# A change to a kernel

A Trainium2 kernel in Tile. Each change is traced through the code before it is run; then its result is given, and at the end why.

## The inputs

From the reference program:

~~~python
D_MODEL = 1024
BATCH = 1
SEQ = 256
DEPTH = 1
SB_HEADS = 8
SB_HEAD_DIM = 64
SB_WIDTH = SB_HEADS * SB_HEAD_DIM
DIFF_HEADS = 4
DIFF_HEAD_DIM = 64
DIFF_V_DIM = 2 * DIFF_HEAD_DIM
DIFF_QK_WIDTH = DIFF_HEADS * 2 * DIFF_HEAD_DIM
DIFF_V_WIDTH = DIFF_HEADS * DIFF_V_DIM
N_BRANCHES = 2
IN_WIDTH = 3 * SB_WIDTH + 2 * DIFF_QK_WIDTH + DIFF_V_WIDTH + N_BRANCHES * D_MODEL
Q_BLOCK = 128
N_EXPERTS = 32
TOP_K = 4
D_EXPERT = D_MODEL
SWIGLU_LIMIT = 7.0
SWIGLU_ALPHA = 1.702
RMS_EPS = 1e-6
N_MOD = 6
kernel_name = 'hybrid_sb_diffattn_moe_block'
_drawn_inputs = setup_inputs
def setup_inputs(seed: int = 0) -> dict:
    key = jax.random.key(seed)
    ks = jax.random.split(key, 24)
    D = D_MODEL
    L = DEPTH
    def nrm(k, shape, std):
        return jax.random.normal(k, shape, jnp.float32) * std
    return {
        'x': nrm(ks[0], (BATCH, SEQ, D), 1.0),
        'c': nrm(ks[1], (BATCH, D), 1.0),
        'w_mod': nrm(ks[2], (L, D, N_MOD * D), 0.5 * D ** -0.5),
        'b_mod': nrm(ks[3], (L, N_MOD * D), 0.01),
        'g_pre_mix': 1.0 + nrm(ks[4], (L, D), 0.05),
        'g_post_mix': 1.0 + nrm(ks[5], (L, D), 0.05),
        'w_in': nrm(ks[6], (L, D, IN_WIDTH), D ** -0.5),
        'lambda_q1': nrm(ks[7], (L, DIFF_HEAD_DIM), 0.1),
        'lambda_k1': nrm(ks[8], (L, DIFF_HEAD_DIM), 0.1),
        'lambda_q2': nrm(ks[9], (L, DIFF_HEAD_DIM), 0.1),
        'lambda_k2': nrm(ks[10], (L, DIFF_HEAD_DIM), 0.1),
        'g_subln': 1.0 + nrm(ks[11], (L, DIFF_V_DIM), 0.05),
        'w_branch_sb': nrm(ks[12], (L, SB_WIDTH, D), SB_WIDTH ** -0.5),
        'w_branch_diff': nrm(ks[13], (L, DIFF_V_WIDTH, D), DIFF_V_WIDTH ** -0.5),
        'w_out': nrm(ks[14], (L, D, D), D ** -0.5),
        'g_pre_ffn': 1.0 + nrm(ks[15], (L, D), 0.05),
        'g_post_ffn': 1.0 + nrm(ks[16], (L, D), 0.05),
        'w_router': nrm(ks[17], (L, D, N_EXPERTS), D ** -0.5),
        'b_router': nrm(ks[18], (L, N_EXPERTS), 0.01),
        'w_gate_up': nrm(ks[19], (L, N_EXPERTS, D, 2 * D_EXPERT), D ** -0.5),
        'b_gate_up': nrm(ks[20], (L, N_EXPERTS, 2 * D_EXPERT), 0.01),
        'w_down': nrm(ks[21], (L, N_EXPERTS, D_EXPERT, D), D_EXPERT ** -0.5),
        'b_down': nrm(ks[22], (L, N_EXPERTS, D), 0.01),
    }
def setup_inputs(seed=0):
    import zlib
    import numpy as np
    out = dict(_drawn_inputs(seed))
    spreads = {}
    factors = {'lambda_k1': 200.0,
     'lambda_q2': 8.0,
     'lambda_k2': 8.0,
     'g_post_ffn': 4.062,
     'b_router': 2.814,
     'b_gate_up': 8.0,
     'b_down': 8.0,
     'lambda_q1': 64.0}
    for name, (base, spread) in spreads.items():
        noise = np.random.default_rng([zlib.crc32(name.encode()), seed]).standard_normal(out[name].shape)
        drawn = base * np.exp(spread * noise) if base else spread * noise
        out[name] = __import__('jax').numpy.asarray(drawn.astype(out[name].dtype))
    for name, factor in factors.items():
        out[name] = (out[name] * factor).astype(out[name].dtype)
    return out
~~~

## The kernel

This version passes the check below. Parts that the changes do not touch are left out, as marked.

~~~python
from contextlib import ExitStack
import concourse.bass as bass
import concourse.tile as tile
from concourse import mybir
from concourse._compat import with_exitstack
FT = mybir.dt.float32
FR = mybir.dt.float32r
I32 = mybir.dt.int32
U32 = mybir.dt.uint32
AF = mybir.ActivationFunctionType
OP = mybir.AluOpType
AX = mybir.AxisListType
PSUM = bass.MemoryType.PSUM
D = 1024
S = 256
NK = D // 128
E = 32
TOPK = 4
EPS = 1e-6
LAM_INIT = 0.2
N_SPLIT = 2
EXP_LN = "natural_log_exp_and_others"
N_LATE = 6
CHUNKS = ((64, 32), (96, 32), (128, 64), (192, 64))
class Slots:
    def __init__(self, nc):
        self.nc = nc
        self.items = []
        self.queue = {}
        self.gone = set()
        self.pools = {}
        self.tiles = {}
        self.issued = 0
    def occupant(self, name, slot):
        self.queue.setdefault(slot, []).append(name)
    def add(self, src, shape, slot, pieces=1):
        self.items.append((src, shape, slot, pieces))
        self.occupant(len(self.items) - 1, slot)
        return len(self.items) - 1
    def ready(self, name, slot):
        q = self.queue[slot]
        at = q.index(name)
        return slot in self.pools and all(o in self.gone for o in q[:at])
    def pump(self):
        while self.issued < len(self.items):
# ... lines 46 to 48 left out
            t = self.pools[slot].tile([128] + list(shape), FT, name=f"w{slot}", tag=f"w{slot}")
# ... lines 50 to 56 left out
    def again(self, i, slot):
        src, shape, _, _ = self.items[i]
        self.tiles[i] = self.pools[slot].tile([128] + list(shape), FT, name=f"w{slot}", tag=f"w{slot}")
        self.nc.sync.dma_start(self.tiles[i], src)
    def data(self, name, slot, shape, dt=FT):
        assert self.ready(name, slot), name
        return self.pools[slot].tile(shape, dt, name=name, tag=f"w{slot}")
    def done(self, *names):
        self.gone.update(names)
        self.pump()
    def get(self, i):
        return self.tiles[i]
@with_exitstack
def hybrid_layer(ctx: ExitStack, tc: tile.TileContext, x, c, w_mod, b_mod, g_pre_mix, g_post_mix,
                 w_in, lambda_q1, lambda_k1, lambda_q2, lambda_k2, g_subln, w_branch_sb,
                 w_branch_diff, w_out, g_pre_ffn, g_post_ffn, w_router, b_router, w_gate_up,
                 b_gate_up, w_down, b_down, out):
    nc = tc.nc
    mm = nc.tensor.matmul
    W = Slots(nc)
    def rows_of(src, q, n):
        return src[q * n * 128:(q + 1) * n * 128].rearrange("(k p) f -> p k f", p=128)
    def mod_item(g, q, slot):
        c0, width = MODS[g]
        n = 4096 // width
        i_mod.setdefault(g, []).append(W.add(rows_of(w_mod[0, :, c0:c0 + width], q, n), (n, width), slot,
                                             2 if g in "ac" and q == 1 else 1))
    MODS = {"c": (1024, 1024), "a": (0, 1024), "g": (2048, 1024), "h": (3072, 1024), "s": (4096, 1024), "f": (5120, 1024)}
    i_mod, i_win = {}, []
# ... lines 86 to 90 left out
    for g in range(11):
        if g in mods_at:
            mod_item(*mods_at[g], 1 if g % 2 or g > 9 else 3)
        if g < 10:
            i_win.append(W.add(w_in[0, :, g * 512:(g + 1) * 512].rearrange("(k p) f -> p k f", p=128), (8, 512),
                               win_slot[g], 4 if g < 2 else 1))
        if g == 0:
            for q in range(2):
                mod_item("a", q, 2 + q)
    for name, slot in (("sb", 4), ("df", 5), ("gt", 6), ("yT", 7)):
        W.occupant(name, slot)
    i_br = [W.add([w[0, :, c0:c0 + 512].rearrange("(k p) f -> p k f", p=128) for w in (w_branch_sb, w_branch_diff)],
                  (8, 512), slot) for c0, slot in ((0, 4), (512, 2))]
    i_out = [W.add(rows_of(w_out[0], q, 4), (4, D), slot) for q, slot in ((0, 0), (1, 5))]
    i_moe = len(W.items)
    order = [3, 1, 4, 2, 6, 7, 0, 5, 8, 9]
    def moe_slot():
        return order[(len(W.items) - i_moe) % len(order)]
    i_gu, i_dn = {}, {}
    def gu_items(j):
        i_gu[j] = [W.add(rows_of(w_gate_up[0, j], q, 2), (2, 2048), moe_slot()) for q in range(4)]
    def dn_items(j):
        i_dn[j] = [W.add(rows_of(w_down[0, j], q, 4), (4, D), moe_slot(), (2, 4)[q] if j == E - 1 else 1)
                   for q in range(2)]
    for j in range(E):
        if 0 < j < E - 1:
            gu_items(j)
            dn_items(j - 1)
        elif j == 0:
            gu_items(j)
        else:
            dn_items(j - 1)
            gu_items(j)
            dn_items(j)
    early = ctx.enter_context(tc.tile_pool(name="early", bufs=1))
    for slot in range(8):
        W.pools[slot] = early
    keep = ctx.enter_context(tc.tile_pool(name="keep", bufs=1))
    small = ctx.enter_context(tc.tile_pool(name="small", bufs=2))
    nc.scalar.preload_act_table_set(EXP_LN)
    rows = keep.tile([89, 128], FT, name="rows")
    xt = keep.tile([128, 2, D], FT, name="xt")
    r0 = 0
    cuts = {}
    for name, src in (("c", c), ("b_mod", b_mod), ("g_pre_mix", g_pre_mix), ("g_post_mix", g_post_mix),
                      ("g_pre_ffn", g_pre_ffn), ("g_post_ffn", g_post_ffn), ("g_subln", g_subln)):
        n = src.shape[1] // 128
        nc.sync.dma_start(rows[r0:r0 + n, :], src.rearrange("o (r p) -> (o r) p", p=128))
        if name == "c":
            nc.sync.dma_start(xt, x[0].rearrange("(t p) d -> p t d", p=128))
        cuts[name] = r0
        r0 += n
    W.pump()
    ident = keep.tile([128, 128], FT, name="ident")
# ... lines 145 to 147 left out
    ones = keep.tile([128, 128], FT, name="ones")
    nc.vector.memset(ones, 1.0)
    eps = keep.tile([128, 1], FT, name="eps")
    nc.vector.memset(eps, EPS)
    iota = keep.tile([128, S], FT, name="iota")
    nc.gpsimd.iota(iota, pattern=[[1, S]], base=1, channel_multiplier=0, allow_small_or_imprecise_dtypes=True)
    cols = keep.tile([128, 89], FT, name="cols")
    modc = keep.tile([128, 48], FT, name="modc")
    af = keep.tile([128, NK], FT, name="af")
    bcol = keep.tile([128, E * 16], FT, name="bcol")
    br = keep.tile([128, E], FT, name="br")
    nc.gpsimd.dma_start(br, bass.AP(tensor=b_router.tensor, offset=b_router.offset, ap=[[0, 128], [1, E]]))
    ggf = keep.tile([128, NK], FT, name="ggf")
    comb = keep.tile([128, 2, E], FT, name="comb")
    rank = keep.tile([128, 2, E], FT, name="rank")
    cnt = keep.tile([1, 2, E + 1], I32, name="cnt")
    rs = keep.tile([128, 2], FT, name="rs")
    m8 = keep.tile([128, 2, 8], FT, name="m8")
    oh = keep.tile([128, 2, TOPK, E], FT, name="oh")
    msk = keep.tile([128, 2, E], FT, name="msk")
    def col(name, n=NK):
        return cols[:, cuts[name]:cuts[name] + n]
    state_act = {}
    def rstd_of(ssum, n, name, w=1):
        r = small.tile([128, w], FT, name=name + "_r")
        nc.scalar.activation(r, ssum, AF.Ln, bias=eps, scale=1.0 / n)
        state_act["exp"] = nc.scalar.activation(r, r, AF.Exp, scale=-0.5)
        return r
    class Mod:
        def __init__(self, g, psp, sbp, mtag, ptag, stag):
            self.g, self.psp, self.sbp, self.ptag, self.stag = g, psp, sbp, ptag, stag
            self.c0, self.width = MODS[g]
            self.w = self.width // 4
            self.ps = psp.tile([128, self.w], FT, name="ps_mod", tag=mtag)
        def step(self, q):
            n = 4096 // self.width
            wt = W.get(i_mod[self.g][q])
            for kk in range(n):
                k = q * n + kk
                for s in range(4):
                    mm(self.ps[32 * s:32 * s + 32, :], cact[:, k, :], wt[:, kk, self.w * s:self.w * (s + 1)],
                       start=(k == 0), stop=(k == NK - 1), skip_group_check=True)
            W.done(i_mod[self.g][q])
        def spread(self, k):
            wt = W.get(i_mod[self.g][k // 4])[:, k % 4, :]
            if k == 0:
                self.acc = self.sbp.tile([128, self.width], FT, name="mod_acc", tag="macc", bufs=1)
                nc.vector.tensor_scalar(self.acc, wt, sg[:, k:k + 1], None, op0=OP.mult)
            else:
                nc.vector.scalar_tensor_tensor(self.acc, wt, sg[:, k:k + 1], self.acc, op0=OP.mult, op1=OP.add)
            if k % 4 == 3:
                W.done(i_mod[self.g][k // 4])
        def gather_spread(self):
            for s in range(4):
                mm(self.ps[32 * s:32 * s + 32, :], ones[:, :32], self.acc[:, self.w * s:self.w * (s + 1)],
                   start=True, stop=True, skip_group_check=True)
            self.finish()
        def finish(self):
            rw = self.sbp.tile([128, self.w], FT, name="mod_rows", tag=self.stag)
            nc.vector.tensor_copy(rw, self.ps)
            nj = self.w // 128
            pt = self.psp.tile([128, nj, 128], FT, name="ps_modt", tag=self.ptag)
# ... lines 210 to 217 left out
    def mod(m):
        return modc[:, 8 * m:8 * m + 8]
    def bcast_row(dst, colt, psp, ptag):
        for h in range(2):
            pb = psp.tile([128, 4, 128], FT, name="ps_bc", tag=ptag)
            for j in range(4):
                k = 4 * h + j
                nc.tensor.transpose(pb[:, j, :], colt[:, k:k + 1].to_broadcast([128, 128]), ident)
            nc.vector.tensor_copy(dst[h], pb.rearrange("p a b -> p (a b)"))
    left = ExitStack()
    mq = left.enter_context(tc.tile_pool(name="mixl", bufs=1))
    def close_left():
        left.close()
        W.pools[8] = W.pools[9] = ctx.enter_context(tc.tile_pool(name="late", bufs=1))
        W.pump()
    with tc.tile_pool(name="mix", bufs=1, side="right") as mp, \
            tc.tile_pool(name="work", bufs=3, side="right") as wk, \
            tc.tile_pool(name="psp", bufs=3, space=PSUM) as psp, tc.tile_pool(name="psa", bufs=4, space=PSUM) as psa, \
            tc.tile_pool(name="psm", bufs=1, space=PSUM) as psm:
        def proj_ps(shape, name):
            return psp.tile(shape, FT, name=name, tag="p")
        def att_ps(shape, name):
            return psa.tile(shape, FT, name=name, tag="a")
        def wk3(shape, name, dt=FT):
            return wk.tile(shape, dt, name=name, tag="tc", bufs=3)
        cact = mp.tile([128, NK, 32], FT, name="cact")
        wra = mp.tile([128, NK, E], FT, name="wra")
        cst = mp.tile([128, E], FT, name="cst")
        sumi = mp.tile([128, E], FT, name="sumi")
        nc.vector.tensor_reduce(sumi, ident.rearrange("p (s e) -> p e s", e=E), AX.X, OP.add)
        wr = mp.tile([128, NK, E], FT, name="wr")
        nc.gpsimd.dma_start(wr, w_router[0].rearrange("(k p) e -> p k e", p=128))
        nuinc = mp.tile([128, 128], FT, name="nuinc")
# ... lines 251 to 253 left out
        ustr = mp.tile([128, 128], FT, name="ustr")
        nc.gpsimd.tensor_tensor(ustr, ones, nuinc, op=OP.add)
        nones = mp.tile([128, 128], FT, name="nones")
        nc.vector.memset(nones, -1.0)
        dist = mp.tile([128, 384], FT, name="dist")
# ... lines 259 to 265 left out
        lv = mp.tile([128, 4, 64], FT, name="lv")
# ... lines 267 to 269 left out
        for t in range(2):
            ss = small.tile([128, 1], FT, name="ss")
# ... lines 272 to 275 left out
        for k2 in range(4):
# ... lines 277 to 281 left out
            pys.append(py)
        W.done("y1")
        pc = psm.tile([128, 128], FT, name="ps_c", tag="m")
        nc.tensor.transpose(pc[:, :89], rows, ident[:89, :89])
        nc.vector.tensor_copy(cols, pc[:, :89])
        sg = mp.tile([128, NK], FT, name="sg")
# ... lines 288 to 292 left out
        def all_steps(g):
            m = Mod(g, psm, wk, "m", "m", "tc")
            for q in range(2):
                m.step(q)
            m.finish()
        am = mp.tile([128, NK], FT, name="am")
        hT = mq.tile([128, 2, NK, S], FR, name="hT", tag="hT")
        def make_h(bias):
            for k in range(NK):
                hx = wk3([128, S], "hx")
                if bias:
                    nc.scalar.activation(hx, pys[k // 2][:, k % 2, :], AF.Identity, bias=mod(0)[:, k:k + 1],
                                         scale=am[:, k:k + 1])
                else:
                    nc.scalar.activation(hx, pys[k // 2][:, k % 2, :], AF.Copy, scale=am[:, k:k + 1])
                nc.vector.tensor_copy(hT[:, 0, k, :], hx)
                state_act["h"] = nc.vector.tensor_tensor(hT[:, 1, k, :], hx, hT[:, 0, k, :].bitcast(FT),
                                                         op=OP.subtract)
        all_steps("c")
        nc.vector.scalar_tensor_tensor(am, mod(1), 1.0, col("g_pre_mix"), op0=OP.add, op1=OP.mult)
        make_h(False)
        def shift_share(w):
            sh = wk3([128, NK, 32], "sh")
            nc.vector.tensor_copy(sh, mod(0)[:, :, None].to_broadcast([128, NK, 32]))
            pb = psm.tile([128, 128], FT, name="ps_sh", tag="m")
# ... lines 318 to 323 left out
            pt = psm.tile([128, 128], FT, name="ps_sht", tag="m")
            nc.tensor.transpose(pt, rw, ident)
            share = mp.tile([128, 4], FT, name="share")
            nc.vector.tensor_copy(share, pt[:, 0:128:32])
            return share
        def split(w):
            hi = mq.tile(list(w.shape), FR, name="whi", tag="wh", bufs=N_SPLIT)
            lo = mq.tile(list(w.shape), FR, name="wlo", tag="wl", bufs=N_SPLIT)
            nc.scalar.copy(hi, w)
            nc.vector.tensor_tensor(lo, w, hi.bitcast(FT), op=OP.subtract)
            return hi, lo
        def passes(w_pair, x_pair):
            return ((w_pair[0], x_pair[0]), (w_pair[0], x_pair[1]), (w_pair[1], x_pair[0]))
# ... lines 337 to 341 left out
        def split_ahead(n):
            while state["next"] < len(quarters) and len(ready) < n:
                kind, g, q = quarters[state["next"]]
                item = {"win": i_win, "br": i_br, "out": i_out}[kind][g]
# ... lines 346 to 350 left out
                elif kind == "br":
                    w = wt[:, 4 * q[0]:4 * q[0] + 4, 256 * q[1]:256 * q[1] + 256]
                else:
                    w = wt[:, q // 2 * 2:q // 2 * 2 + 2, 512 * (q % 2):512 * (q % 2) + 512]
                ready.append(split(w))
                state["next"] += 1
                if q in (3, (1, 1)) and item != i_win[0]:
                    W.done(item)
        def next_quarter():
            split_ahead(N_SPLIT)
            return ready.pop(0)
        banks = {}
        def unit_T(g, q, evac, stack=None):
            if q == 0:
                banks[g] = [proj_ps([128, 2, S], "ps_p") for _ in range(2)]
            wp = next_quarter()
            if g == 0 and q == 3:
                stack.enter_context(tc.issue_after(state_act["mod"].ins))
            for f in range(4):
                ps = banks[g][f // 2]
                for kk in range(2):
                    k = 2 * q + kk
                    for i, (w, a) in enumerate(passes(wp, (0, 1))):
                        mm(ps[:, f % 2, :], w[:, kk, f * 128:(f + 1) * 128], hT[:, a, k, :],
                           start=(k == 0 and i == 0 and f % 2 == 0), stop=(k == NK - 1 and i == 2),
                           skip_group_check=True)
                if q == 3 and f % 2 and evac:
                    evac(f - 1, ps)
        def unit_V(g, q, dst):
# ... lines 380 to 382 left out
            for t in range(2):
                ps = banks[g][t]
                for kk in range(2):
                    k = 2 * q + kk
                    for i, (w, a) in enumerate(passes(wp, (0, 1))):
                        mm(ps, hT[:, a, k, t * 128:(t + 1) * 128], w[:, kk, :],
                           start=(k == 0 and i == 0), stop=(k == NK - 1 and i == 2), skip_group_check=True)
                if q == 3:
                    nc.vector.tensor_copy(dst[:, t, :], ps)
        def to(dst, scale=None):
            def evac(f0, ps):
                if f0:
                    nc.vector.tensor_scalar(dst[:, f0:f0 + 2, :], ps, scale or 1.0, None, op0=OP.mult)
                else:
                    nc.scalar.activation(dst[:, f0:f0 + 2, :], ps, AF.Copy, scale=scale or 1.0)
            return evac
        data = {}
        def unit(u):
            g, q = divmod(u, 4)
            if g == 0 and q == 0:
                sb = W.data("sb", 4, [128, 3, 4, S])
                data["sb"] = (sb[:, 0], sb[:, 1], sb[:, 2].rearrange("p (t a) s -> p t (a s)", t=2))
            if g == 3 and q == 0:
                df = W.data("df", 5, [128, 3, 4, S])
                data["df"] = (df[:, 0], df[:, 1], df[:, 2].rearrange("p (t a) s -> p t (a s)", t=2))
                yT = W.data("yT", 7, [128, 2, 2, 4, S], FR)
                data["ys"] = (yT[:, 0, 0], yT[:, 0, 1])
                data["yd"] = (yT[:, 1, 0], yT[:, 1, 1])
            if g == 6 and q == 0:
                data["gt"] = W.data("gt", 6, [128, 16, S])
            if g < 6:
                d = data["sb" if g < 3 else "df"][g % 3]
                if u < 4:
                    with ExitStack() as stack:
                        unit_T(g, q, None, stack)
                    if u == 2:
                        all_steps("a")
                    if u == 3:
                        share = shift_share(W.get(i_win[0]))
                        W.done(i_win[0])
                        make_h(True)
                        for f in range(4):
# ... lines 425 to 433 left out
        def diagonal(t):
            dg = t.rearrange("p (a b) -> p a b", b=128)[:, 0:3:2, :]
            nc.gpsimd.affine_select(out=dg, in_=dg, pattern=[[0, 2], [1, 128]], compare_op=OP.is_gt, fill=0.0,
                                    base=0, channel_multiplier=-1)
        def sb_z(hp):
            qs, ks, _ = data["sb"]
            pzs = [att_ps([128, 384], "ps_z") for _ in range(2)]
            for b in range(2):
                for s in range(2):
                    q = qs[64 * s:64 * s + 64, hp, 128 * b:]
                    kk = ks[64 * s:64 * s + 64, hp, 128 * b:128 * b + 128]
                    mm(pzs[s][:, 256 * b:256 + 128 * b], kk, q, start=(b == 0), stop=False, skip_group_check=True)
            rms = []
            for s in range(2):
                ab = wk.tile([128, 384], FT, name="ab", tag="ta", bufs=4)
# ... lines 449 to 451 left out
                rm = wk.tile([128, 384], FT, name="rm", tag="tb", bufs=2)
                nc.vector.scalar_tensor_tensor(rm, pzs[s], 0.0, ab, op0=OP.max, op1=OP.add)
                diagonal(rm)
                rms.append(rm)
            sbt[hp] = (pzs, rms)
        def sb_c(hp):
            pzs, rms = sbt[hp]
            aTs = []
            for pz, rm in zip(pzs, rms):
                mm(pz, nuinc, rm, start=False, stop=False, skip_group_check=True)
                mm(pz[:, 128:256], nones, rm[:, 256:384], start=False, stop=True, skip_group_check=True)
                aT = wk3([128, 384], "aT")
                nc.scalar.activation(aT, pz, AF.Exp)
                diagonal(aT)
                aTs.append(aT)
            sbt[hp] = aTs
        def sb_o(hp):
# ... lines 469 to 479 left out
            if hp == 3:
                W.done("sb")
        lp = mp.tile([128, 2, 64], FT, name="lp")
        ls = mp.tile([128, 2], FT, name="ls")
        lam = mp.tile([128, 1], FT, name="lam")
        gsub = mp.tile([128, 1], FT, name="gsub")
        def find_lambda():
            with tc.issue_after(state_act["h"].ins):
                nc.vector.tensor_tensor(lp, lv[:, 0:4:2, :], lv[:, 1:4:2, :], op=OP.mult)
            nc.vector.tensor_reduce(ls, lp, AX.X, OP.add)
            nc.scalar.activation(ls, ls, AF.Exp)
            nc.vector.tensor_tensor(lam, ls[:, 0:1], ls[:, 1:2], op=OP.subtract)
            nc.vector.tensor_scalar(lam, lam, LAM_INIT, None, op0=OP.add)
            nc.vector.tensor_scalar(gsub, col("g_subln", 1), 1.0 - LAM_INIT, None, op0=OP.mult)
        dft = {}
        cut = (slice(0, 128), slice(128, 384))
        def df_z(h):
            qd, kd, _ = data["df"]
            slope = 2.0 ** (-2.0 * (h + 1))
            mx = small.tile([128, 2, 2], FT, name="mx")
            sm = small.tile([128, 2, 2], FT, name="sm")
# ... lines 501 to 506 left out
            for s in range(2):
                z = wk.tile([128, 384], FT, name="z", tag="ta", bufs=4)
                nc.vector.scalar_tensor_tensor(z, dist, slope, pzs[s], op0=OP.mult, op1=OP.add)
                for qb in range(2):
                    nc.vector.tensor_reduce(mx[:, s, qb:qb + 1], z[:, cut[qb]], AX.X, OP.max, negate=True)
                for qb in range(2):
                    nc.scalar.activation(z[:, cut[qb]], z[:, cut[qb]], AF.Exp, bias=mx[:, s, qb:qb + 1],
# ... lines 514 to 522 left out
        def df_o(h):
# ... lines 524 to 528 left out
            wT = wk.tile([128, 384], FT, name="wT", tag="tb", bufs=2)
# ... lines 530 to 532 left out
            mm(po[:, 0, :], wT[:, 0:128], v0, start=True, stop=True, skip_group_check=True)
            mm(po[:, 1, :], wT[:, 128:256], v0, start=True, stop=False, skip_group_check=True)
            mm(po[:, 1, :], wT[:, 256:384], v1, start=False, stop=True, skip_group_check=True)
            od = wk3([128, 2, 128], "od")
            sd = small.tile([128, 2], FT, name="sd")
# ... lines 538 to 543 left out
            if h == 3:
                W.done("df")
        def df_t(h):
            od = dft[h]
            yd = data["yd"]
            pt = att_ps([128, S], "ps_ot")
            for qb in range(2):
                nc.tensor.transpose(pt[:, qb * 128:(qb + 1) * 128], od[:, qb, :], ident)
            nc.vector.tensor_scalar(yd[0][:, h, :], pt, gsub, None, op0=OP.mult)
            nc.vector.scalar_tensor_tensor(yd[1][:, h, :], pt, gsub, yd[0][:, h, :].bitcast(FT), op0=OP.mult,
                                           op1=OP.subtract)
        mods = {}
        def mod_step(g, k):
            if k == 0:
                mods[g] = Mod(g, psm, wk, "m", "m", "tc")
            mods[g].spread(k)
        def mod_part(g, q):
            if q == 0:
                mods[g] = Mod(g, psm, wk, "m", "m", "tc")
            mods[g].step(q)
            if q == 1:
                mods[g].finish()
        def mod_end(g):
            mods[g].gather_spread()
        def preload_exp_ln():
            nc.scalar.preload_act_table_set(EXP_LN)
        after = {}
        for u, f, *a in ((10, find_lambda), (11, sb_z, 0), (12, sb_z, 1), (13, sb_c, 0), (14, sb_o, 0), (15, sb_c, 1), (16, sb_z, 2),
                         (16, sb_o, 1), (18, sb_c, 2), (18, sb_z, 3), (19, sb_o, 2), (20, sb_c, 3), (22, sb_o, 3),
                         (23, df_z, 0), (25, df_z, 1), (26, df_o, 0), (28, df_t, 0), (28, df_o, 1), (29, df_z, 2),
                         (31, df_t, 1), (31, df_z, 3), (32, df_o, 2), (34, df_o, 3), (35, df_t, 2), (37, df_t, 3)):
            after.setdefault(u, []).append((f, a))
        for i in range(16):
            after.setdefault(7 + i, []).append((mod_step, ("gh"[i // 8], i % 8)))
            if i % 8 == 7:
                after.setdefault(9 + i, []).append((mod_end, ("gh"[i // 8],)))
        for i in range(4):
            after.setdefault((25, 29, 33, 39)[i], []).append((mod_part, ("sf"[i // 2], i % 2)))
        for u in range(40):
            unit(u)
            for f, a in after.get(u, []):
                f(*a)
        gt, ys, yd = data["gt"], data["ys"], data["yd"]
        with tc.issue_after(state_act["exp"].ins):
            for h in range(4):
                last = nc.scalar.activation(gt[:, 4 * h:4 * h + 4, :], gt[:, 4 * h:4 * h + 4, :], AF.Sigmoid)
        with tc.issue_after(last.ins):
            preload_exp_ln()
        gtm = [wk.tile([128, 512], FT, name="gtm", tag="ta", bufs=4) for _ in range(2)]
        ggm = mp.tile([128, NK], FT, name="ggm")
# ... lines 594 to 609 left out
        mg = mq.tile([128, 2, NK, S], FR, name="mg", tag="hT")
        for i2 in range(4):
            i0 = 2 * i2
            for b, y in enumerate((ys, yd)):
                wp = next_quarter()
                ps = proj_ps([128, 2, S], "ps_b")
                for a in range(2):
                    for k in range(4):
                        for i, (w, v) in enumerate(passes(wp, y)):
                            mm(ps[:, a, :], w[:, k, a * 128:(a + 1) * 128], v[:, k, :],
                               start=(k == 0 and i == 0), stop=(k == 3 and i == 2))
                g = gt[:, 8 * b + i0:8 * b + i0 + 2, :]
                nc.vector.tensor_tensor(g, ps, g, op=OP.mult)
# ... lines 623 to 625 left out
            nc.vector.tensor_tensor(mg[:, 1, i0:i0 + 2, :], g0, mg[:, 0, i0:i0 + 2, :].bitcast(FT), op=OP.subtract)
        W.done("gt", "yT")
        nc.vector.tensor_tensor(ggf, mod(5), col("g_post_ffn"), op=OP.mult)
        pso, pqs, xTs, tms, sss = {}, {}, {}, {}, {}
        pr = psm.tile([128, 2, E], FT, name="ps_r", tag="m")
        def out_unit(k2, h):
            if k2 == 0:
                for t in range(2):
                    pso[t, h] = att_ps([128, 512], "ps_out")
            wp = next_quarter()
            for t in range(2):
                for kk in range(2):
                    k = 2 * k2 + kk
                    for i, (w, a) in enumerate(passes(wp, (0, 1))):
                        mm(pso[t, h], mg[:, a, k, t * 128:(t + 1) * 128], w[:, kk, :],
                           start=(k == 0 and i == 0), stop=(k == NK - 1 and i == 2), skip_group_check=True)
        ss1 = small.tile([128, 2, 2], FT, name="ss1")
        ss2 = small.tile([128, 2, 2], FT, name="ss2")
        def out_half(t, h):
            if h == 0 and t:
                both = wk.tile([128, 2, 512], FT, name="tm2", tag="macc", bufs=1)
                tms[t, 0], tms[t, 1] = both[:, 0, :], both[:, 1, :]
            elif not t:
                tms[t, h] = wk.tile([128, 512], FT, name="tm", tag="ta", bufs=4)
            sq = wk3([128, 512], "sq")
            nc.scalar.activation(sq, pso[t, h], AF.Square, accum_out=ss1[:, h, t:t + 1])
            nc.vector.tensor_tensor(tms[t, h], pso[t, h], gtm[h], op=OP.mult)
        def total_rstd(ss, dst):
            st = small.tile([128, 2], FT, name="st")
            nc.vector.tensor_tensor(st, ss[:, 0, :], ss[:, 1, :], op=OP.add)
            nc.scalar.activation(dst, st, AF.Ln, bias=eps, scale=1.0 / D)
            nc.scalar.activation(dst, dst, AF.Exp, scale=-0.5)
        ro = small.tile([128, 2], FT, name="ro")
        def new_x(t, h):
            hs = slice(h * 512, (h + 1) * 512)
            nc.vector.scalar_tensor_tensor(xt[:, t, hs], tms[t, h], ro[:, t:t + 1], xt[:, t, hs], op0=OP.mult,
                                           op1=OP.add)
            nc.scalar.activation(pso[t, h], xt[:, t, hs], AF.Square, accum_out=ss2[:, h, t:t + 1])
        def route_T(t, h):
            px = proj_ps([128, 4, 128], "ps_x1")
            for j in range(4):
                k = 4 * h + j
                nc.tensor.transpose(px[:, j, :], xt[:, t, k * 128:(k + 1) * 128], ident)
            xTs[t, h] = wk3([128, 4, 128], "xT")
            if h:
                nc.scalar.copy(xTs[t, h], px)
            else:
                nc.vector.tensor_copy(xTs[t, h], px)
        def route_mm(t, h):
            if h == 0:
                pqs[t] = att_ps([128, 128], "ps_q")
            for s in range(4):
                mm(pqs[t][32 * s:32 * s + 32, :], wra[:, 4 * h + s, :], xTs[t, h][:, s, :], start=(h == 0),
                   stop=(h == 1), skip_group_check=True)
        def route_top(t):
# ... lines 681 to 684 left out
            lg = small.tile([128, E], FT, name="lg")
            nc.vector.scalar_tensor_tensor(lg, pl, rs[:, t:t + 1], cst, op0=OP.mult, op1=OP.add)
            ix = small.tile([128, 8], U32, name="ix")
            nc.vector.max(m8[:, t, :], lg)
            nc.vector.max_index(ix, m8[:, t, :], lg)
            ixf = small.tile([128, TOPK], FT, name="ixf")
# ... lines 691 to 694 left out
        def route_rank(t):
            mm(pr[:, t, :], ustr, msk[:, t, :], start=(t == 0), stop=True)
            if t == 0:
                mm(pr[:, 1, :], ones, msk[:, 0, :], start=True, stop=False)
            nc.vector.scalar_tensor_tensor(rank[:, t, :], pr[:, t, :], 1.0, msk[:, t, :], op0=OP.add, op1=OP.mult)
        for k2 in range(4):
# ... lines 701 to 721 left out
    mk = ctx.enter_context(tc.tile_pool(name="moe", bufs=1, side="right"))
    wk = ctx.enter_context(tc.tile_pool(name="ework", bufs=1, side="right"))
    dram = ctx.enter_context(tc.tile_pool(name="dram", bufs=1, space=bass.MemoryType.DRAM))
    aov = mk.tile([128, 256], FT, name="aov")
    aov_far = dram.tile([128, 1280], FT, name="aov_far")
    rp = mk
    bd = wk.tile([2 * E, 512], FT, name="bd", tag="guo")
    for h in range(2):
        nc.gpsimd.dma_start(bd[h * E:(h + 1) * E, :], b_down[0, :, h * 512:(h + 1) * 512])
    psy = ctx.enter_context(tc.tile_pool(name="psy", bufs=1, space=PSUM))
    pst = ctx.enter_context(tc.tile_pool(name="pst", bufs=2, space=PSUM))
    yps = [[psy.tile([128, 512], FT, name=f"y{t}{h}") for h in range(2)] for t in range(2)]
    def counts_and_weights():
        pn = pst.tile([1, E], FT, name="ps_n", tag="t")
        for t in range(2):
            mm(pn, ones[:, 0:1], msk[:, t, :], start=(t == 0), stop=(t == 1))
        cf = rp.tile([1, E + 2], FT, name="cf")
        nc.vector.memset(cf, 0.0)
        nc.vector.tensor_copy(cf[:, 1:E + 1], pn)
        nc.vector.tensor_copy(cnt[:, 0, :], cf[:, 1:E + 2])
        nc.vector.tensor_reduce(cf[:, E + 1:E + 2], cf[:, 1:1 + N_LATE], AX.X, OP.max)
        nc.vector.memset(cf[:, 1:1 + N_LATE], 0.0)
        nc.vector.tensor_tensor(cnt[:, 1, :], cf[:, 0:E + 1], cf[:, 1:E + 2], op=OP.max)
        pw = rp.tile([128, 2, TOPK], FT, name="pw")
        ng = rp.tile([128, 2], FT, name="ng")
        nc.vector.tensor_scalar(ng, m8[:, :, 0], -1.0, None, op0=OP.mult)
        sm4 = rp.tile([128, 2], FT, name="sm4")
        for t in range(2):
            nc.scalar.activation(pw[:, t, :], m8[:, t, :TOPK], AF.Exp, bias=ng[:, t:t + 1], accum_out=sm4[:, t:t + 1])
        nc.vector.reciprocal(sm4, sm4)
        nc.vector.tensor_tensor(pw, pw, sm4[:, :, None].to_broadcast([128, 2, TOPK]), op=OP.mult)
        for t in range(2):
            nc.vector.tensor_tensor(oh[:, t], oh[:, t], pw[:, t, :, None].to_broadcast([128, TOPK, E]), op=OP.mult)
            nc.vector.tensor_reduce(comb[:, t, :], oh[:, t].rearrange("p j e -> p e j"), AX.X, OP.add)
    psg = ctx.enter_context(tc.tile_pool(name="psg", bufs=1, space=PSUM))
    def modulated(dst, src, k):
        if k % 2:
            nc.scalar.activation(dst, src, AF.Identity, bias=bf[:, k:k + 1], scale=af[:, k:k + 1])
        else:
            nc.vector.tensor_scalar(dst, src, af[:, k:k + 1], bf[:, k:k + 1], op0=OP.mult, op1=OP.add)
    def gather(experts, s0, C, tag):
        n = len(experts)
        p = wk.tile([128, 2, n, C], FT, name="p", tag="p")
# ... lines 765 to 768 left out
        xe = wk.tile([128, NK, n, C], FT, name="xe", tag=tag)
        w = 2 if n * C > 128 else 4
        for k0 in range(0, NK, w):
            px = pst.tile([128, w, n * C], FT, name="ps_x", tag="t")
            for j in range(w):
                for t in range(2):
                    mm(px[:, j, :], xt[:, t, (k0 + j) * 128:(k0 + j + 1) * 128],
                       p[:, t].rearrange("p a b -> p (a b)"), start=(t == 0), stop=(t == 1))
            for j in range(w):
                k = k0 + j
                modulated(xe[:, k].rearrange("p a b -> p (a b)"), px[:, j, :], k)
        return xe
    def scatter_rows(e, s0, tag, bufs, C=64):
        n = 128 // C
        pw = wk.tile([128, 2, n, C], FT, name="pwt", tag="pwt")
        for t in range(2):
            nc.vector.tensor_scalar(pw[:, t], iota[:, None, s0:s0 + C].to_broadcast([128, n, C]),
                                    rank[:, t, e:e + 1], comb[:, t, e:e + 1], op0=OP.is_equal, op1=OP.mult)
        pp = pst.tile([128, S], FT, name="ps_s", tag="t")
        for t in range(2):
            nc.tensor.transpose(pp[:, t * 128:(t + 1) * 128], pw[:, t].rearrange("p a b -> p (a b)"), ident)
        st = wk.tile([128, S], FT, name="st_e", tag=tag, bufs=bufs)
        nc.scalar.copy(st, pp)
        return st
    def up_mm(e, C, xe, release=False):
        n = 128 // C
        nb = 4 // n
        pg = psg.tile([128, nb, 512], FT, name="ps_g", tag="g")
        for k in range(NK):
            wt = W.get(i_gu[e][k // 2])
            for b in range(nb):
                for s in range(n):
                    c0 = s * nb * 512 + b * 512
                    mm(pg[s * C:(s + 1) * C, b, :], xe[:, k, :], wt[:, k % 2, c0:c0 + 512],
                       start=(k == 0), stop=(k == NK - 1), skip_group_check=True)
            if release and k % 2:
                W.done(i_gu[e][k // 2])
        return pg
    def up_out(pg, b, tag, bufs):
        gu = wk.tile([128, 512], FT, name="gu", tag=tag, bufs=bufs)
        if b % 2:
            nc.vector.tensor_copy(gu, pg[:, b, :])
        else:
            nc.scalar.copy(gu, pg[:, b, :])
        return gu
    def up_act(e, C, b, gu, act):
        pt = pst.tile([128, 4, 128], FT, name="ps_t", tag="t")
        for j in range(4):
            nc.tensor.transpose(pt[:, j, :], gu[:, j * 128:(j + 1) * 128], ident)
        gate = wk.tile([128, 4, 64], FT, name="gate", tag="gate")
        up = wk.tile([128, 4, 64], FT, name="up", tag="up")
        sig = act[:, 4 * b:4 * b + 4, :]
        for m, dst in enumerate((gate, up)):
            b0 = e * 16 + 8 * m
            if C == 64:
                nc.vector.tensor_tensor(dst, pt[:, :, 64 * m:64 * m + 64],
                                        bcol[:, b0 + 4 * b:b0 + 4 * b + 4, None].to_broadcast([128, 4, 64]),
                                        op=OP.add)
            else:
                bias = bcol[:, b0:b0 + 8].rearrange("p (s j) -> p j s", j=4)
                nc.vector.tensor_tensor(dst.rearrange("p j (s c) -> p j s c", c=C),
# ... lines 830 to 832 left out
        nc.scalar.activation(sig, gate, AF.Sigmoid, scale=1.702)
        nc.vector.tensor_scalar(up, up, 7.0, -7.0, op0=OP.min, op1=OP.max)
        nc.vector.scalar_tensor_tensor(up, up, 1.0, gate, op0=OP.add, op1=OP.mult)
        nc.vector.tensor_tensor(sig, sig, up, op=OP.mult)
    def down_32(e, act, tag):
        pd = pst.tile([128, 512], FT, name="ps_d", tag="t")
        for k in range(NK):
            wt = W.get(i_dn[e][k // 4])
            a = act[:, k % 4, (k // 4) * 32:(k // 4) * 32 + 32]
            for h in range(2):
                c0 = 64 * h + 32 * (k % 2)
                mm(pd[c0:c0 + 32, :], a, wt[:, k % 4, h * 512:(h + 1) * 512], start=(k < 2), stop=(k >= NK - 2),
                   skip_group_check=True)
        dn = wk.tile([128, 512], FT, name="dn", tag=tag)
        nc.vector.tensor_copy(dn, pd)
        return dn
    def down(e, C, act, tag, release=False):
        nj = C // 8
        pd = pst.tile([128, 512], FT, name="ps_d", tag="t")
        for k in range(NK):
            wt = W.get(i_dn[e][k // 4])
            a = act[:, k % nj, (k // nj) * C:(k // nj) * C + C]
            for h in range(2):
                mm(pd[64 * h:64 * h + C, :], a, wt[:, k % 4, h * 512:(h + 1) * 512],
                   start=(k == 0), stop=(k == NK - 1), skip_group_check=True)
            if release and k % 4 == 3:
                W.done(i_dn[e][k // 4])
        dn = wk.tile([128, 512], FT, name="dn", tag=tag)
        if e < E - 1:
            nc.vector.tensor_copy(dn, pd)
        else:
            state_act["down"] = nc.scalar.copy(dn, pd)
        return dn
    def more_scatter(e, i, a):
        s0, C = CHUNKS[i]
        st = scatter_rows(e, s0, "so", 1, C)
        scatter(down(e, C, a, "guo") if C == 64 else down_32(e, a, "guo"), st)
    def scatter(dn, st, first=False):
        for t in range(2):
            for h in range(2):
                mm(yps[t][h], st[64 * h:64 * h + 64, t * 128:(t + 1) * 128], dn[64 * h:64 * h + 64, :],
                   start=first, stop=False, skip_group_check=True)
    def scatter_bias():
        c2 = wk.tile([128, 2, 2, E], FT, name="c2", tag="pwt")
        nc.vector.tensor_copy(c2, comb[:, :, None, :].to_broadcast([128, 2, 2, E]))
        pct = pst.tile([2 * E, S], FT, name="ps_ct", tag="t")
        for t in range(2):
            nc.tensor.transpose(pct[:, t * 128:(t + 1) * 128], c2[:, t].rearrange("p a e -> p (a e)"), ident)
        ct = wk.tile([2 * E, S], FT, name="ct", tag="so")
        nc.vector.tensor_copy(ct, pct)
        for t in range(2):
            for h in range(2):
                mm(yps[t][h], ct[h * E:(h + 1) * E, t * 128:(t + 1) * 128], bd[h * E:(h + 1) * E, :], start=False,
                   stop=False, skip_group_check=True)
    def chunk_act(i, write):
        s0, C = CHUNKS[i]
        if i == 0:
            return aov.rearrange("p (j m) -> p j m", m=64), None
        a = wk.tile([128, C // 8, 64], FT, name="ao", tag="xo")
        far = aov_far[:, (s0 - 96) * 8:(s0 - 96 + C) * 8].rearrange("p (j m) -> p j m", m=64)
        if not write:
            nc.scalar.dma_start(a, far)
        return a, far
    def more_down(e, i, count):
        s0, C = CHUNKS[i]
        with tc.If(count > s0):
            more_scatter(e, i, chunk_act(i, False)[0])
            if i + 1 < len(CHUNKS):
                more_down(e, i + 1, count)
    def more_up(e, i, count):
        s0, C = CHUNKS[i]
        with tc.If(count > s0):
            xo = gather([e], s0, C, "xo")[:, :, 0, :] if i else pairs[e // 2][:, :, e % 2, 64:96]
            pg = up_mm(e, C, xo)
            a, far = chunk_act(i, True)
            for b in range(C // 32):
                up_act(e, C, b, up_out(pg, b, "guo", 1), a)
            if far is not None:
                nc.scalar.dma_start(far, a)
            if i + 1 < len(CHUNKS):
                more_up(e, i + 1, count)
    def all_more(e, i, count):
        s0, C = CHUNKS[i]
        with tc.If(count > s0):
            if i == 0:
                for q in range(4):
                    W.again(i_gu[e][q], redo_slots[q])
                for q in range(2):
                    W.again(i_dn[e][q], redo_slots[4 + q])
            pg = up_mm(e, C, gather([e], s0, C, "xo")[:, :, 0, :])
            a = wk.tile([128, C // 8, 64], FT, name="ao", tag="xo")
            for b in range(C // 32):
                up_act(e, C, b, up_out(pg, b, "guo", 1), a)
            more_scatter(e, i, a)
            if i + 1 < len(CHUNKS):
                all_more(e, i + 1, count)
    def load_count(i, j):
        return nc.values_load(cnt[0:1, i, j:j + 1], min_val=0, max_val=S)
    redo_slots = [W.items[k][2] for k in i_gu[E - 1] + i_dn[E - 2]]
    free_slot = next(i for i in order if i not in redo_slots + [W.items[k][2] for k in i_dn[E - 1]])
    pairs, gus, acts, sts, dns = {}, {}, {}, {}, {}
    def gather_pair(j):
        pairs[j // 2] = gather([j, j + 1], 0, 64 if j < N_LATE else 96, "xe")
    def activate(j):
        acts[j] = wk.tile([128, 8, 64], FT, name="act", tag="act", bufs=2)
        for b in range(2):
            up_act(j, 64, b, gus[j][b], acts[j])
    for j in range(E):
        if j >= 2:
            scatter(dns[j - 2], sts[j - 2], j == 2)
        if j == 3:
            scatter_bias()
        if j % 2 == 0:
            gather_pair(j)
        if j:
            activate(j - 1)
        if j == E - 1:
            for e in (j - 1, j):
                sts[e] = scatter_rows(e, 0, "st_e", 2)
            gtf = W.pools[free_slot].tile([128, 2, 512], FT, name="gtf", tag=f"w{free_slot}")
            gtf = [gtf[:, h, :] for h in range(2)]
            bcast_row(gtf, ggf, pst, "t")
            dns[j - 1] = down(j - 1, 64, acts[j - 1], "dn")
        pg = up_mm(j, 64, pairs[j // 2][:, :, j % 2, 0:64], j < N_LATE)
        gus[j] = [up_out(pg, b, "gu", 2) for b in range(2)]
        if j == 0:
            counts_and_weights()
        elif j < E - 1:
            sts[j - 1] = scatter_rows(j - 1, 0, "st_e", 2)
            dns[j - 1] = down(j - 1, 64, acts[j - 1], "dn", j <= N_LATE)
        else:
            scatter(dns[j - 1], sts[j - 1])
            activate(j)
        if j >= N_LATE:
            with tc.If(load_count(1, j) > 64):
                if j > N_LATE:
                    more_down(j - 1, 0, load_count(0, j - 1))
                more_up(j, 0, load_count(0, j))
        W.done(*(i_gu[j] if j >= N_LATE else []), *(i_dn[j - 1] if j > N_LATE else []))
    with tc.If(load_count(1, E) > 64):
        more_down(E - 1, 0, load_count(0, E - 1))
        for e in range(N_LATE):
            all_more(e, 0, load_count(0, e))
    dns[E - 1] = down(E - 1, 64, acts[E - 1], "dn")
    with tc.issue_after(state_act["down"].ins):
        nc.scalar.preload_act_table_set(EXP_LN)
    scatter(dns[E - 1], sts[E - 1])
    for t in range(2):
        ss = small.tile([128, 2], FT, name="sso")
        tmp, sq = (W.pools[i].tile([128, 2, 512], FT, name="fin", tag=f"w{i}") for i in redo_slots[2 * t:2 * t + 2])
        for h in range(2):
            nc.scalar.activation(sq[:, h, :], yps[t][h], AF.Square, accum_out=ss[:, h:h + 1])
            nc.vector.tensor_tensor(tmp[:, h, :], yps[t][h], gtf[h], op=OP.mult)
        sa = small.tile([128, 1], FT, name="sa")
        nc.vector.tensor_tensor(sa, ss[:, 0:1], ss[:, 1:2], op=OP.add)
        r = rstd_of(sa, D, "rz")
        for h in range(2):
            hs = slice(h * 512, (h + 1) * 512)
            nc.vector.scalar_tensor_tensor(tmp[:, h, :], tmp[:, h, :], r, xt[:, t, hs], op0=OP.mult, op1=OP.add)
            eng = nc.sync if h else nc.scalar
            eng.dma_start(out[0, t * 128:(t + 1) * 128, hs], tmp[:, h, :])
_INS = ['x', 'c', 'w_mod', 'b_mod', 'g_pre_mix', 'g_post_mix', 'w_in', 'lambda_q1', 'lambda_k1', 'lambda_q2',
        'lambda_k2', 'g_subln', 'w_branch_sb', 'w_branch_diff', 'w_out', 'g_pre_ffn', 'g_post_ffn', 'w_router',
        'b_router', 'w_gate_up', 'b_gate_up', 'w_down', 'b_down']
_OUTS = [((1, S, D), 'float32')]
def kernel(**inputs):
# ... lines 999 to 1002 left out
    from concourse.bass_utils import run_bass_kernel_spmd as _run
    nc = _bacc.Bacc("TRN2", target_bir_lowering=False, num_devices=1)
    arrays, args = {}, []
    for name in _INS:
        a = _np.ascontiguousarray(inputs[name])
        arrays[f"in_{name}_dram"] = a
        args.append(nc.dram_tensor(f"in_{name}_dram", a.shape, _mybir.dt.from_np(a.dtype), kind="ExternalInput").ap())
    for i, (shape, dtype) in enumerate(_OUTS):
        dt = _mybir.dt.from_np(_np.dtype(dtype))
        args.append(nc.dram_tensor(f"out_{i}_dram", shape, dt, kind="ExternalOutput").ap())
    with _tile.TileContext(nc) as tc:
        hybrid_layer(tc, *args)
    r = _run(nc, [arrays], core_ids=[0])
# ... lines 1016 to 1018 left out
~~~

## The check

Each version is built for the chip and then run in the instruction-level simulator with its race detector on. The run must end, and the outputs must be finite and agree with the reference within bounds. A version can fail by a data race, a semaphore race, a deadlock, NaN or inf, wrong values, a read of memory that it has not written, or a refusal by the build. The simulator fills memory that was never written with NaN and refuses most reads of bytes that still belong to an earlier tile. Tile gives a tile its slot at its first write; tiles of one tag take their slots in the order in which the code first writes them, while other ready work may be reordered; a deadlock over slots is found when the kernel is built.

## Change 1, to the kernel above

~~~diff
--- before.py
+++ after.py
@@ -107,8 +107,9 @@
     def moe_slot():
         return order[(len(W.items) - i_moe) % len(order)]
     i_gu, i_dn = {}, {}
-    def gu_items(j):
-        i_gu[j] = [W.add(rows_of(w_gate_up[0, j], q, 2), (2, 2048), moe_slot()) for q in range(4)]
+    def gu_items(j, qs=range(4)):
+        i_gu.setdefault(j, []).extend(W.add(rows_of(w_gate_up[0, j], q, 2), (2, 2048), moe_slot(),
+                                            2 if j == E - 1 and q == 3 else 1) for q in qs)
     def dn_items(j):
         i_dn[j] = [W.add(rows_of(w_down[0, j], q, 4), (4, D), moe_slot(), (2, 4)[q] if j == E - 1 else 1)
                    for q in range(2)]
@@ -119,8 +120,9 @@
         elif j == 0:
             gu_items(j)
         else:
+            gu_items(j, range(2))
             dn_items(j - 1)
-            gu_items(j)
+            gu_items(j, range(2, 4))
             dn_items(j)
     early = ctx.enter_context(tc.tile_pool(name="early", bufs=1))
     for slot in range(8):
@@ -790,11 +792,12 @@
         st = wk.tile([128, S], FT, name="st_e", tag=tag, bufs=bufs)
         nc.scalar.copy(st, pp)
         return st
-    def up_mm(e, C, xe, release=False):
+    def up_mm(e, C, xe, release=False, pg=None, ks=range(NK)):
         n = 128 // C
         nb = 4 // n
-        pg = psg.tile([128, nb, 512], FT, name="ps_g", tag="g")
-        for k in range(NK):
+        if pg is None:
+            pg = psg.tile([128, nb, 512], FT, name="ps_g", tag="g")
+        for k in ks:
             wt = W.get(i_gu[e][k // 2])
             for b in range(nb):
                 for s in range(n):
@@ -946,33 +949,40 @@
             gather_pair(j)
         if j:
             activate(j - 1)
-        if j == E - 1:
+        xe = pairs[j // 2][:, :, j % 2, 0:64]
+        if j < E - 1:
+            pg = up_mm(j, 64, xe, j < N_LATE)
+        else:
             for e in (j - 1, j):
                 sts[e] = scatter_rows(e, 0, "st_e", 2)
             gtf = W.pools[free_slot].tile([128, 2, 512], FT, name="gtf", tag=f"w{free_slot}")
             gtf = [gtf[:, h, :] for h in range(2)]
             bcast_row(gtf, ggf, pst, "t")
+            pg = up_mm(j, 64, xe, ks=range(NK // 2))
             dns[j - 1] = down(j - 1, 64, acts[j - 1], "dn")
-        pg = up_mm(j, 64, pairs[j // 2][:, :, j % 2, 0:64], j < N_LATE)
+            scatter(dns[j - 1], sts[j - 1])
+            up_mm(j, 64, xe, pg=pg, ks=range(NK // 2, NK))
         gus[j] = [up_out(pg, b, "gu", 2) for b in range(2)]
         if j == 0:
             counts_and_weights()
         elif j < E - 1:
             sts[j - 1] = scatter_rows(j - 1, 0, "st_e", 2)
             dns[j - 1] = down(j - 1, 64, acts[j - 1], "dn", j <= N_LATE)
-        else:
-            scatter(dns[j - 1], sts[j - 1])
-            activate(j)
-        if j >= N_LATE:
+        if N_LATE <= j < E - 1:
             with tc.If(load_count(1, j) > 64):
                 if j > N_LATE:
                     more_down(j - 1, 0, load_count(0, j - 1))
                 more_up(j, 0, load_count(0, j))
-        W.done(*(i_gu[j] if j >= N_LATE else []), *(i_dn[j - 1] if j > N_LATE else []))
+        if j < E - 1:
+            W.done(*(i_gu[j] if j >= N_LATE else []), *(i_dn[j - 1] if j > N_LATE else []))
+    with tc.If(load_count(1, E - 1) > 64):
+        more_down(E - 2, 0, load_count(0, E - 2))
+        more_up(E - 1, 0, load_count(0, E - 1))
+        more_down(E - 1, 0, load_count(0, E - 1))
     with tc.If(load_count(1, E) > 64):
-        more_down(E - 1, 0, load_count(0, E - 1))
         for e in range(N_LATE):
             all_more(e, 0, load_count(0, e))
+    activate(E - 1)
     dns[E - 1] = down(E - 1, 64, acts[E - 1], "dn")
     with tc.issue_after(state_act["down"].ins):
         nc.scalar.preload_act_table_set(EXP_LN)
~~~

### Trace

1. The diff, hunk by hunk.
- `gu_items(j, qs=range(4))`: appends to `i_gu[j]`. Item q=3 of expert 31 gets 2 pieces. Shape (2, 2048).
- Item order for j=31: gate/up q0,q1, then dn30, then q2,q3, then dn31. Slots of the last eight items move, and so does `redo_slots`.
- `up_mm`: takes an existing `pg` (tag "g") and a range `ks`.
- Loop body at j=31: half of `up_mm`, then `down(30)`, `scatter`, second half. `activate(31)` leaves the loop.
- Tail: the If of expert 31 moves out of the loop and takes `more_down(31)`. `W.done` is skipped at j=31. `activate(E - 1)` comes after both Ifs.

2. Slots. MoE items count from 0: gu0 is 0–3, and iteration j (1..30) starts at 4+6(j-1). j=1: gu1 4–7, dn0 8–9. j=30: gu30 178–181, dn29 182–183. Last: gu31 q0,q1 = 184,185; dn30 = 186,187; q2,q3 = 188,189; dn31 = 190,191. With `order = [3, 1, 4, 2, 6, 7, 0, 5, 8, 9]` these go to slots 6,7 / 0,5 / 8,9 / 3,1. `moe_slot()` is evaluated before the `append` inside `W.add`, and `extend` consumes its generator item by item, so the index advances by one each time. `i_gu[31]` stays in q order, and `W.get(i_gu[e][k // 2])` reads the right quarter.

3. Do all eight get issued with no `W.done` at j=31? Their previous occupants are items 174–181: gu29 q2,q3, dn28, gu30. `W.done(*(i_gu[j] ...), *(i_dn[j - 1] ...))` at j=29 covers gu29 and dn28, and at j=30 covers gu30 and dn29. So every occupant is gone by the end of j=30, the pump can issue the remainder, and each `W.get` at j=31 finds a tile. The pump's body is partly left out. Items after 191 do not exist, so the skipped call releases nothing that anyone awaits.

4. Two pieces for a (2, 2048) item: the splitting lines are left out. The size divides by 2 on either free dimension, as 4 and 2 do for the (4, D) items. Nothing printed shows a fault.

5. `redo_slots` = 6,7,8,9,0,5. `free_slot`: 3 and 1 belong to dn31, so it is 4. Slot 4 last held item 182, dn29 q0, read by `down(29)` and `more_down(29)`, both in iteration 30, ahead of `gtf`. Its first write is `bcast_row`, after those reads. `gtf` needs 4 KiB of a 16 KiB slot.

6. Does `W.again` overwrite live weights? It targets slots 6,7,8,9 (gu31) and 0,5 (dn30). Readers of gu31 are the two halves of `up_mm` and `more_up(E - 1, ...)`; of dn30, `down(30)` and `more_down(E - 2, ...)`. All sit in the loop or in the first If, written before the second. The final `down(E - 1, ...)` reads dn31 in slots 3 and 1, which no redo touches. The later `tmp, sq` tiles take 6,7 and then 8,9, written after all_more. No live tile is displaced.

7. Split `up_mm`. First call `ks` = 0..3, second 4..7 with the same `pg`. `start=(k == 0)` falls in the first, `stop=(k == NK - 1)` in the second. Could the matmuls between them clear its bits? The Trainium skill (PSUM page) says `first_mm` clears the bank of its output on the quadrants it writes. `pd` is a `pst` tile, `scatter` writes `yps` with start False, and `pg` owns its two banks in `psg`. Within `pg`, s=0 and s=1 write partitions 0–63 and 64–127, and b selects the bank, so the k=0 starts do not hit each other. The sum over 8 values of k is whole before `up_out`, since `gus[j]` follows the second call.

8. Can the interleaving deadlock? TensorE at j=31 needs gu31 q0,q1, then dn30, then q2,q3; the item list has exactly that order. `scatter` waits for the VectorE copy of `pd`, which waits only on `down` and on the freeing of "dn" (one buffer). dns[29] was scattered at the top of iteration 31. `sts[30]` and `sts[31]` take both "st_e" buffers; sts[28] and sts[29] have already been consumed. Tag "g" has one buffer: the j=31 tile follows the reads of pg30 and of the pg in `more_up(30)`. No cycle.

9. Count conditions. `cnt[:, 1, j]` is the max of cf[j] and cf[j+1], that is of counts j-1 and j (late ones zeroed). For j=31 this covers experts 30 and 31, exactly the three calls in the first If. For E it is the max of count 31 and the largest of the first six, which still opens `all_more` whenever one exceeds 64. Middle trip j=10: counts 9 and 10, unchanged. No overflow chunk is lost or done twice.

10. `aov` and `aov_far`: `more_down(30)` reads expert 30's values, `more_up(31)` overwrites them, and the newly placed `more_down(31)` reads them. Is a read possible before the write, with all in one If? Chunk 0 runs through `aov`, an SBUF tile; later chunks use `aov_far`, a DRAM tile whose store and reload are both Tile-tracked DMAs. The skill's DMA page says a dependent DMA needs the first one's completion semaphore; Tile tracks the RAW and emits that wait. Each chunk is read under the same `count > s0` as its write, so nothing unwritten is read.

11. Tiles live across the Ifs: `gus[31]` fills both "gu" buffers, while code inside uses "guo"; `pairs[15]` ("xe") is read at 64:96, gathered with width 96; `sts[31]` is untouched because the inner scatter uses "so". `activate(31)` afterwards takes one of two "act" buffers, and acts[29] and acts[30] were read by `down` before. "gate" and "up" have one buffer, but their uses inside an If end before `activate` writes.

12. `state_act["down"]`: `more_down(31)` sets it inside the If, then the final `down` sets it again before `issue_after` reads it, so the edge starts from the copy outside the Ifs. The preload of EXP_LN therefore stays behind the Sigmoids of `activate(31)`, since `down` depends on them. Some lines of `up_act` are left out; its arguments here are those of any C=64 expert.

13. Forecast: no step leads to a failure. The riskiest new access is the read of `aov`/`aov_far` by `more_down(E - 1, ...)` in the same If as its producer; `more_up(E - 1, ...)` stands just before it under the same counts, on tracked tiles. Next comes the redo load into dn30's slots, closed by the placement of `more_down(E - 2, ...)` in the earlier If. Residual doubt lies in the hidden piece splitting and in scheduling around the Ifs. A pass is expected.

Verdict before the run: it passes the check (chance of passing: 88 in 100).

### Result

The version passed the check.

## Why change 1 passed

A near version deadlocked:

~~~text
DeadlockException: Deadlock detected!
Tile w6_19722 (needed by I-19721, BassTileConditionalBlock from kernel.py::920) is waiting for a slot of tag 'w6' (without tag= or offset=, a tile's tag is its name) of pool 'early' (bufs=1); all of that tag's slots are held by w6_18275.
If the tiles on a line above must be live at the same time, raise bufs= for their tag or give some of them another tag.
  line 1023, in kernel: with _tile.TileContext(nc) as tc:
~~~

From that version to this one:

~~~diff
--- before.py
+++ after.py
@@ -743,5 +743,4 @@
         nc.vector.tensor_copy(cnt[:, 0, :], cf[:, 1:E + 2])
         nc.vector.tensor_reduce(cf[:, E + 1:E + 2], cf[:, 1:1 + N_LATE], AX.X, OP.max)
-        nc.vector.tensor_tensor(cf[:, E + 1:E + 2], cf[:, E + 1:E + 2], cf[:, E - 1:E], op=OP.max)
         nc.vector.memset(cf[:, 1:1 + N_LATE], 0.0)
         nc.vector.tensor_tensor(cnt[:, 1, :], cf[:, 0:E + 1], cf[:, 1:E + 2], op=OP.max)
@@ -977,8 +976,9 @@
         if j < E - 1:
             W.done(*(i_gu[j] if j >= N_LATE else []), *(i_dn[j - 1] if j > N_LATE else []))
-    with tc.If(load_count(1, E) > 64):
+    with tc.If(load_count(1, E - 1) > 64):
         more_down(E - 2, 0, load_count(0, E - 2))
         more_up(E - 1, 0, load_count(0, E - 1))
         more_down(E - 1, 0, load_count(0, E - 1))
+    with tc.If(load_count(1, E) > 64):
         for e in range(N_LATE):
             all_more(e, 0, load_count(0, e))
~~~

The easiest place to break is the reuse of gate/up slots by `all_more`. `redo_slots` is 6, 7, 8, 9, 0, 5: expert 31's gate/up quarters and expert 30's down weights. `W.again` allocates new tiles under those tags in a pool with `bufs=1`, so each old tile must be released first, and its release waits for its last reader. Those readers include `more_up(E - 1, 0, ...)` and `more_down(E - 2, 0, ...)`.

The builder schedules a conditional block as one unit. The passing code closes the block of these readers and only then opens `with tc.If(load_count(1, E) > 64):` around `all_more`; the old tiles can be released between the two.

The near version put readers and reloads under one `If`. The block then needs a slot whose holder is released only after that same block. The message reports the wait: w6_19722, needed by a `BassTileConditionalBlock`, waits while w6_18275 holds the only `w6` slot. The holder is likely expert 31's first gate/up quarter, item 184, in slot 6. The rule that decides is one buffer per tag plus block-wise scheduling; the message shows the wait for the slot, and the code shows why the split avoids it. Expert 31's down weights sit in slots 3 and 1, outside `redo_slots`, so reading them after the second block is harmless.

On a chip. No chip run of this version is shown, and a pass in the simulator leaves that open.

The trace in hindsight. The forecast was right. Step 6 decided it: it listed the slots and placed every reader of gu31 and dn30 "in the loop or in the first If, written before the second". It asked only about overwriting live weights, though, and step 8 sought deadlock only in the order inside iteration 31. Neither stated that a block is scheduled as one unit, which makes the split necessary. Step 1 is false where it says that the slots of the last eight items move: only four change, expert 31's gate/up quarters 0 and 1 (from 0, 5 to 6, 7) and expert 30's two down items (from 6, 7 to 0, 5); quarters 2 and 3 stay in 8 and 9 and expert 31's down weights in 3 and 1. The forecast does not rest on it, since step 2 gives the right slots. Steps 3, 4 and 12 rested partly on left-out lines of `pump` and `up_act`; the pass settles for the simulator the piece splitting and the scheduling around the blocks left open in step 13.

To carry over. When work is moved between conditional blocks, check for each single-buffer tag allocated inside a block whether the tile now holding the slot came from outside and still has a reader in that same block.
